# A change to a kernel

A Trainium2 kernel in Tile. Each change is traced through the code before it is run; then its result is given, and at the end why.

## The inputs

From the reference program:

~~~python
D_MODEL = 1024
BATCH = 1
SEQ = 2048
DEPTH = 1
DEC_BATCH = 1
DEC_SEQ = 32
PAST_LEN = 2048
CHUNK = 64
PAST_CHUNKS = 8
BAND = PAST_CHUNKS * CHUNK
W_LRU = D_MODEL // 2
LRU_BLOCKS = 8
LRU_BLOCK = W_LRU // LRU_BLOCKS
CONV_W = 4
RG_C = 8.0
HEAD_DIM = 64
W_ATT = D_MODEL // 2
N_HEADS = W_ATT // HEAD_DIM
MAX_REL = 256
PLE_DIM = 256
EPS = 1e-6
NEG = -1e30
IN_WIDTH = 2 * W_LRU + 4 * W_ATT
SPLITS = [W_LRU, 2 * W_LRU, 2 * W_LRU + W_ATT, 2 * W_LRU + 2 * W_ATT, 2 * W_LRU + 3 * W_ATT]
kernel_name = 'hybrid_rglru_chunkband_stream_step'
_drawn_inputs = setup_inputs
def setup_inputs(seed: int = 0) -> dict:
    key = jax.random.key(seed)
    ks = jax.random.split(key, 32)
    nrm = lambda k, s, sc: jax.random.normal(k, s, jnp.float32) * sc
    keep_s = min(BAND, PAST_LEN)
    u = jax.random.uniform(ks[20], (DEPTH, W_LRU), jnp.float32, 0.9, 0.999) ** (1.0 / RG_C)
    return {
        'x_prompt': nrm(ks[0], (BATCH, SEQ, D_MODEL), 1.0),
        'x_sample': nrm(ks[1], (DEC_BATCH, DEC_SEQ, D_MODEL), 1.0),
        'p_prompt': nrm(ks[2], (DEPTH, BATCH, SEQ, PLE_DIM), 1.0),
        'p_sample': nrm(ks[3], (DEPTH, DEC_BATCH, DEC_SEQ, PLE_DIM), 1.0),
        'cache_k': nrm(ks[4], (DEPTH, DEC_BATCH, keep_s, N_HEADS, HEAD_DIM), 1.0),
        'cache_v': nrm(ks[5], (DEPTH, DEC_BATCH, keep_s, N_HEADS, HEAD_DIM), 1.0),
        'state_conv': nrm(ks[6], (DEPTH, DEC_BATCH, CONV_W - 1, W_LRU), 1.0),
        'state_lru': nrm(ks[7], (DEPTH, DEC_BATCH, W_LRU), 0.5),
        'norm_g': 1.0 + nrm(ks[8], (DEPTH, D_MODEL), 0.01),
        'w_in': nrm(ks[9], (DEPTH, D_MODEL, IN_WIDTH), D_MODEL ** -0.5),
        'conv_w': nrm(ks[10], (DEPTH, CONV_W, W_LRU), CONV_W ** -0.5),
        'conv_b': nrm(ks[11], (DEPTH, W_LRU), 0.01),
        'gate_a_w': nrm(ks[12], (DEPTH, LRU_BLOCKS, LRU_BLOCK, LRU_BLOCK), LRU_BLOCK ** -0.5),
        'gate_a_b': nrm(ks[13], (DEPTH, W_LRU), 0.01),
        'gate_x_w': nrm(ks[14], (DEPTH, LRU_BLOCKS, LRU_BLOCK, LRU_BLOCK), LRU_BLOCK ** -0.5),
        'gate_x_b': nrm(ks[15], (DEPTH, W_LRU), 0.01),
        'lru_lambda': jnp.log(u / (1.0 - u)),
        'q_norm_g': 1.0 + nrm(ks[16], (DEPTH, HEAD_DIM), 0.01),
        'k_norm_g': 1.0 + nrm(ks[17], (DEPTH, HEAD_DIM), 0.01),
        'rel_bias': nrm(ks[18], (DEPTH, 2 * MAX_REL + 1, N_HEADS), 0.1),
        'w_out': nrm(ks[19], (DEPTH, W_LRU + W_ATT, D_MODEL), (W_LRU + W_ATT) ** -0.5),
        'ple_norm_g': 1.0 + nrm(ks[21], (DEPTH, D_MODEL), 0.01),
        'w_ple_gate': nrm(ks[22], (DEPTH, D_MODEL, D_MODEL), D_MODEL ** -0.5),
        'w_ple_proj': nrm(ks[23], (DEPTH, PLE_DIM, D_MODEL), PLE_DIM ** -0.5),
    }
def setup_inputs(seed=0):
    import zlib
    import numpy as np
    out = dict(_drawn_inputs(seed))
    spreads = {}
    factors = {'cache_k': 2.861,
     'norm_g': 5.959,
     'gate_a_b': 53.511,
     'gate_x_b': 34.258,
     'q_norm_g': 8.0,
     'k_norm_g': 5.711,
     'rel_bias': 8.0,
     'ple_norm_g': 64.0,
     'conv_b': 6.633}
    for name, (base, spread) in spreads.items():
        noise = np.random.default_rng([zlib.crc32(name.encode()), seed]).standard_normal(out[name].shape)
        drawn = base * np.exp(spread * noise) if base else spread * noise
        out[name] = __import__('jax').numpy.asarray(drawn.astype(out[name].dtype))
    for name, factor in factors.items():
        out[name] = (out[name] * factor).astype(out[name].dtype)
    return out
~~~

## The kernel

This version passes the check below. Parts that the changes do not touch are left out, as marked.

~~~python
import math
from contextlib import ExitStack, nullcontext
import concourse.bass as bass
import concourse.tile as tile
from concourse import mybir
from concourse._compat import with_exitstack
F32 = mybir.dt.float32
F16 = mybir.dt.float16
BF16 = mybir.dt.bfloat16
U32 = mybir.dt.uint32
AF = mybir.ActivationFunctionType
OP = mybir.AluOpType
AX = mybir.AxisListType
PSUM = bass.MemoryType.PSUM
DRAM = bass.MemoryType.DRAM
D = 1024
SEQ = 2048
NS = 32
NT = SEQ // 128
CW = 256
NCH = SEQ // CW
H = 8
HD = 64
# ... lines 24 to 26 left out
SAMPLE = -1
LAG, SP = 5, 3
# ... lines 29 to 36 left out
):
    nc = tc.nc
    def pool(name, bufs=1, space=None, stack=ctx, side="left"):
        kw = dict(name=name, bufs=bufs)
        if space is not DRAM:
            kw["side"] = side
        if space is not None:
            kw["space"] = space
        if space is not DRAM:
            kw["reuse_waits"] = "tile"
        return stack.enter_context(tc.tile_pool(**kw))
    cp = pool("const")
    dp = pool("dram", space=DRAM)
    sm = pool("small", bufs=2)
# ... lines 51 to 59 left out
    def floor2(dst, src):
        nc.vector.tensor_scalar(dst, src, 1e-30, None, op0=OP.max)
        nc.vector.tensor_scalar(dst.bitcast(U32), dst.bitcast(U32), EXPMASK, None, op0=OP.bitwise_and)
    ident, ones = cp.tile([128, 128], BF16, name="ident"), cp.tile([128, 128], BF16, name="ones")
# ... lines 64 to 79 stand in the diff
        nc.gpsimd.tensor_tensor(dst, dst, pw[:R, :n], op=OP.pow)
    def absmax(dst, src):
        nc.vector.tensor_reduce(dst, src, axis=AX.X if len(src.shape) == 2 else AX.XY, op=OP.max,
                                apply_absolute_value=True)
# ... lines 84 to 90 left out
    scP, nscP, iscP, ratS, sS, mbS, mgq = (c1(f"s{j}") for j in range(7))
    gkq0, gkqP, gkS = (c1(f"gkq{j}", HD) for j in range(3))
    gqS = gkq0
    xT_s = cp.tile([128, 16, NS], F16, name="xT_s")
    hl_s = cp.tile([128, 2, 4, NS], F16, name="hl_s")
    def rows(i):
        return NS if i == SAMPLE else 128
# ... lines 98 to 109 stand in the diff
    we_d = dp.tile([128, 2, 2, 2, 512], F16, name="wed")
    def w_max(absums, after=None):
        m = sm.tile([128, 1], F32, tag="m", name="m")
        nc.vector.tensor_reduce(m, absums, axis=AX.X, op=OP.max)
        ma = sm.tile([128, 1], F32, tag="ma", name="ma")
        all_max(ma, m, after)
        return ma
    def w_factors(ma, gcol, gsrc, u, u_mul):
        mul = 2.0 ** 14
        if gcol is not None:
            nc.vector.tensor_scalar(ma, ma, gb[:, gcol:gcol + 1], None, op0=OP.mult)
            mul = 2.0 ** 13
        r = sm.tile([128, 1], F32, tag="r", name="r")
        nc.vector.reciprocal(r, ma)
        nc.vector.tensor_scalar(u, ma, u_mul / mul, None, op0=OP.mult)
        sg = sm.tile([128, 8], F32, tag="sg", name="sg")
        if gcol is not None:
# ... lines 127 to 130 left out
    def split(hi, lo, src, s, hi_eng="pool"):
# ... lines 132 to 137 left out
        nc.vector.scalar_tensor_tensor(lo, src, s, hi, op0=OP.mult, op1=OP.subtract)
    def T(tag, shape, dtype, bufs, p):
        return p.tile(shape, dtype, tag=tag, name=tag, bufs=bufs)
    def bc(v, R, n=HD):
# ... lines 142 to 146 left out
    def products(ps, R, l, r, first, last):
        for j, (a, e) in enumerate(((0, 0), (0, 1), (1, 0))):
            if R == NS:
                m = nc.tensor.matmul(ps[j * NS:(j + 1) * NS], lhsT=l(a), rhs=r(e), start=first, stop=last)
            else:
                m = nc.tensor.matmul(ps[:R], lhsT=l(a), rhs=r(e), start=first and j == 0, stop=last and j == 2)
        return m
    def sum3(z, ps):
        nc.scalar.activation(z[:NS], ps[:NS], AF.Copy)
        for j in range(1, 3):
            nc.vector.tensor_tensor(z[:NS], ps[j * NS:(j + 1) * NS], z[:NS], op=OP.add)
    esr, esp, esl, es0 = ExitStack(), ExitStack(), ExitStack(), ExitStack()
    wp = pool("wbig", bufs=4, side="right")
    xtp = pool("xt", stack=esr, side="right")
    pv = pool("pv", stack=esr, side="right")
    pr = pool("pr", stack=esp, side="right")
    wlp = pool("wlp", stack=esl)
    lc = pool("lc", stack=esl)
# ... lines 165 to 173 stand in the diff
        all_max(gb[:, j:j + 1], gmax[:, j:j + 1])
    def Tp(tag, shape, dtype=F32, bufs=1):
        return (pv if tag in ("t512", "vTo", "ga") else pr).tile(shape, dtype, tag=tag, name=tag, bufs=bufs)
    xraw, xTa, xT = {}, {}, {}
# ... lines 178 to 181 left out
    def prep_x(i):
        R, x = rows(i), xraw.pop(i)
        xn = Tp("xn", [128, 2, D], F16)
        ssq = sm.tile([128, 1], F32, tag="ssq", name="ssq")
        nc.scalar.activation(xn[:R, 0], x[:R], AF.Square, scale=2.0 ** -8, accum_out=ssq[:R])
        rs = sm.tile([128, 1], F32, tag="rs", name="rs")
# ... lines 188 to 201 left out
    def load_w_in(b, sts):
        c0 = 1024 + b * 512 if b < 4 else (b - 4) * 512
# ... lines 204 to 207 left out
    def prep_w_in(b, sts):
# ... lines 209 to 212 left out
        with tc.high_priority():
            ma = w_max(a)
# ... lines 215 to 219 left out
    pj, last_mm = {}, []
    def proj(i, b):
        R = rows(i)
        ps = ps_p.tile([128, 512], F32, tag="p", name="psp")
        for k in range(8):
            m = products(ps, R, lambda a: xTa[i][:, a * 8 + k, :R], lambda e: wA[b][:, k, e], k == 0, k == 7)
        last_mm[:] = [m]
        if i == SAMPLE:
            z = Tp("t512", [128, 512], F32, 2)
            sum3(z, ps)
            ps = z
        pj[i, b] = ps
        POST[b](i)
    def head_norm(ps, R, mul, add):
        sq = Tp("t512", [128, 512], F32, 2)
        nc.scalar.activation(sq[:R], ps[:R], AF.Square)
        ssq = sm.tile([128, H], F32, tag="ssqh", name="ssqh")
        nc.vector.tensor_reduce(ssq[:R], heads(sq, R), axis=AX.X, op=OP.add)
        f = sm.tile([128, H], F32, tag="fh", name="fh")
        rstd(f[:R], ssq[:R], mul, add[:R], H)
        return f
    def post_k(i):
        R, ps = rows(i), pj.pop((i, 1))
        f = head_norm(ps, R, 2.0 ** -6, e_k)
        kf = Tp("t512", [128, 512], F32, 2)
        nc.vector.tensor_tensor(heads(kf, R), heads(ps, R), bc(f[:R], R), op=OP.mult)
        if i == SAMPLE or i >= NT - 4:
            ko = Tp("t512", [128, 512], F32, 2)
            nc.gpsimd.tensor_tensor(heads(ko, R), heads(kf, R), gain(gk_b, R), op=OP.mult)
            nc.sync.dma_start(out_sk if i == SAMPLE else out_pk[(i - NT + 4) * 128:(i - NT + 5) * 128, :], ko[:R])
        nc.gpsimd.tensor_tensor(heads(kf, R), heads(kf, R), gain(gkS if i == SAMPLE else gkqP, R), op=OP.mult)
        kN = Tp("kN", [128, H, 2, HD], F16)
        nc.scalar.activation(kN[:R, :, 0], heads(kf, R), AF.Copy)
# ... lines 253 to 259 stand in the diff
        qf = Tp("t512", [128, 512], F32, 2)
        nc.vector.tensor_tensor(heads(qf, R), heads(ps, R), bc(f[:R], R), op=OP.mult)
        if i == SAMPLE:
            nc.gpsimd.tensor_tensor(heads(qf, R), heads(qf, R), gain(gqS, R), op=OP.mult)
        qN = Tp("qN", [128, 2, 512], F16)
        nc.scalar.activation(qN[:R, 0], qf[:R], AF.Copy)
        nc.gpsimd.tensor_tensor(qN[:R, 1], qf[:R], qN[:R, 0], op=OP.subtract)
        t = Tp("qTo", [128, 8, 128], F16, 1)
        nc.sync.dma_start_transpose(out=t[:, :, :R], in_=qN[:R].rearrange("p a b -> p (a b)"))
        nc.sync.dma_start(q_d[i], t[:, :, :R])
    def post_v(i):
        R, ps = rows(i), pj.pop((i, 2))
        t = Tp("vTo", [128, 2, 512], F16, 2)
        nc.scalar.activation(t[:R, 0], ps[:R], AF.Copy, scale=2.0 ** -20)
        nc.vector.scalar_tensor_tensor(t[:R, 1], ps[:R], 2.0 ** -20, t[:R, 0], op0=OP.mult, op1=OP.subtract)
        if i == SAMPLE or i >= NT - 4:
# ... lines 276 to 282 stand in the diff
        nc.scalar.activation(sg[:R], ps[:R], AF.Sigmoid, scale=u_g[:R])
        t = Tp("ga", [128, 512], F32, 1)
        nc.vector.scalar_tensor_tensor(t[:R], ps[:R], u_g[:R], sg[:R], op0=OP.mult, op1=OP.mult)
        nc.sync.dma_start(ga_d[i], t[:R])
    POST = {0: post_q, 1: post_k, 2: post_v, 3: post_g}
    def stg_tile():
        return T("stg", [128, 2, 512], F32, 3, pr)
    def background():
        def load(src):
            st = stg_tile()
            nc.sync.dma_start(st, src)
            return st
        def cache(src, j):
            return src[0, 0, j * 256:(j + 1) * 256].rearrange("(t p) h d -> p t (h d)", p=128)
        def bound(src):
            m = sm.tile([128, 2], F32, tag="ckm", name="ckm")
            for j in range(2):
                st = load(cache(src, j))
                yield
# ... lines 302 to 308 stand in the diff
        absmax(mgq, gk_b)
        nc.vector.scalar_tensor_tensor(m, mgq, 8.0, m, op0=OP.mult, op1=OP.max)
        floor2(mbS, m)
        nc.vector.reciprocal(sS, mbS)
# ... lines 313 to 316 left out
        nc.vector.tensor_scalar(ratS, mbS, 2.0 ** -28, iscP, op0=OP.mult, op1=OP.mult)
# ... lines 318 to 320 left out
        for j in range(2):
            st = load(cache(cache_k, j))
            yield
            for d in range(2):
                src = st[:, d].rearrange("p (h d) -> p h d", h=H)
                kN = Tp("kN", [128, H, 2, HD], F16)
                nc.scalar.activation(kN[:, :, 0], src, AF.Copy, scale=sS)
# ... lines 328 to 334 stand in the diff
        nc.vector.tensor_copy(mbV, m)
        nc.vector.reciprocal(sV, mbV)
        nc.vector.tensor_scalar(sV, sV, 2.0 ** 14, None, op0=OP.mult)
        nc.vector.reciprocal(ratC, u_v)
        nc.vector.tensor_scalar(ratC, ratC, mbV, 2.0 ** -34, op0=OP.mult, op1=OP.mult)
        for j in range(2):
            st = load(cache(cache_v, j))
            yield
# ... lines 343 to 350 stand in the diff
        jobs = [(u_out[n], None, 0, 1.0, block(w_out[0], wo_d[n], n)) for n in range(2)]
        jobs += [(u_pg[n], 1, PG, 2.0 ** -11, block(w_ple_gate[0], wg_d[n], n)) for n in range(2)]
        jobs.append((u_pe, None, 0, 0.5, [(w_ple_proj[0, :, n * 512:(n + 1) * 512], we_d[:, n], 0) for n in range(2)]))
        for u, gcol, gsrc, um, parts in jobs:
            a = sm.tile([128, 4], F32, tag="absT", name="absT")
            def get(src):
                return load(src.rearrange("(k p) n -> p k n", p=128))
            nxt = get(parts[0][0])
            for j in range(len(parts)):
                st = nxt
                nxt = get(parts[(j + 1) % len(parts)][0])
# ... lines 362 to 369 stand in the diff
                if j + 1 < len(parts):
                    nxt = get(parts[j + 1][0])
                yield
                for k in range(2):
                    hl = Tp("hlA", [128, 2, 512], F16, 2)
                    s = sg[:, k0 + k:k0 + k + 1] if gcol is not None else sg[:, 0:1]
                    split(hl[:, 0], hl[:, 1], st[:, k], s)
                    nc.sync.dma_start(dst[:, k], hl)
    lt = []
    def TL(tag, shape, dtype=F32, bufs=1):
        return lt[0].tile(shape, dtype, tag=tag, name=tag, bufs=bufs)
    def TC(name, shape, dtype=F32):
        return lc.tile(shape, dtype, name=name)
    gw, gwl = (TC(n, [128, 2, 4, 128], F16) for n in ("gw", "gwl"))
    sx, bxs, cl, bnd, ug = TC("sx", [128, 4]), TC("bxs", [128, 4]), TC("cl", [128, 4]), TC("bnd", [128, 2, 4]), TC("ug", [128, 1])
    small = TC("small", [128, 32])
    def lru_factors():
        g4 = stg_tile()
# ... lines 388 to 414 left out
        gm = sm.tile([128, 1], F32, tag="mm", name="gm")
# ... lines 416 to 444 left out
    def l_proj(c, g):
        n = width(c)
        pt = ps_x.tile([128, 2, CW], F32, tag="x", name="psx")
        for j in range(2):
            i = 0
            for k in range(8):
                for a, e in ((0, 0), (0, 1), (1, 0)):
                    if c == SAMPLE:
                        rhs, o = xT_s[:, e * 8 + k], pt[:, j, :n]
                    else:
                        rhs = xT[c][:, :, e * 8 + k, :]
                        o = pt[:, j].rearrange("p (a b) -> p a b", a=2)
                    m = nc.tensor.matmul(o, lhsT=wl[j][:, k, a, g * 128:(g + 1) * 128], rhs=rhs, start=i == 0, stop=i == 23)
                    i += 1
        last_mm[:] = [m]
        if g == 0:
            b = "s" if c == SAMPLE else ""
            C[c] = {k: TL(k + b, [128, 4, n if b else CW], F32, nb) for k, nb in (("i4", 1 if b else 2), ("sl4", 1 if b else 2))}
        xl = TL("xl", [128, CW + 3])
        if c == 0:
            nc.vector.memset(xl[:, 0:3], 0.0)
        elif c == SAMPLE:
            nc.vector.tensor_copy(xl[:, 0:3], col[:, SCV + 3 * g:SCV + 3 * g + 3])
        else:
            nc.vector.tensor_copy(xl[:, 0:3], hist[g])
        nc.scalar.activation(xl[:, 3:3 + n], pt[:, 0, :n], AF.Copy, scale=u_xl)
        z = C[c]["sl4"][:, g, :n]
        nc.vector.tensor_scalar(z, pt[:, 1, :n], u_gl, None, op0=OP.mult)
        hb = small[:, (16 if c == SAMPLE else 0) + 3 * g:][:, :3] if c in (SAMPLE, NCH - 1) else \
            sm.tile([128, 3], F32, tag=f"hist{g}", name=f"hist{g}")
        nc.vector.tensor_copy(hb, xl[:, n:n + 3])
        if c != SAMPLE:
            hist[g] = hb
        xc = C[c]["i4"][:, g, :n]
        nc.gpsimd.tensor_scalar(xc, xl[:, 0:n], col[:, CWT + g:CWT + g + 1], col[:, CB + g:CB + g + 1],
                                op0=OP.mult, op1=OP.add)
        for k in range(1, 4):
            nc.vector.scalar_tensor_tensor(xc, xl[:, k:k + n], col[:, CWT + 4 * k + g:CWT + 4 * k + g + 1],
                                           xc, op0=OP.mult, op1=OP.add)
    def l_split(c, g):
        n = width(c)
        xc = C[c]["i4"][:, g, :n]
        X = TL("X", [128, 2, CW], F16, 2)
# ... lines 488 to 493 left out
    def l_gates(c, g):
        n = width(c)
        if g == 0:
            b = "s" if c == SAMPLE else ""
            for k in ("r4", "th4", "sq4"):
                C[c][k] = TL(k + b, [128, 4, n if b else CW])
        r, xc, i = (C[c][k][:, g, :n] for k in ("r4", "i4", "th4"))
        l_split(c, g)
        X = xs_l.pop((c, g))
        pt = ps_g.tile([128, 2, CW], F32, tag="g", name="psg")
        with tc.issue_after(last_mm[0].ins):
            for o in range(2):
                for w in (gw, gwl):
                    nc.tensor.matmul(pt[:, o, :n], lhsT=w[:, o, g], rhs=X[:, o, :n], start=w is gw, stop=w is gwl)
        for o in range(2):
            q, w = slice(o * 64, o * 64 + 64), slice((1 - o) * 64, (2 - o) * 64)
            nc.scalar.activation(r[q], pt[q, o, :n], AF.Sigmoid, scale=ug[q], bias=col[q, BA + g:BA + g + 1])
            nc.scalar.activation(i[q], pt[w, o, :n], AF.Sigmoid, scale=ug[w], bias=bxs[w, g:g + 1])
        nc.gpsimd.tensor_tensor(xc, i, xc, op=OP.mult)
    def l_tail(c):
# ... lines 514 to 533 left out
        nc.vector.tensor_tensor(z, t["i4"][:, :, :n], z, op=OP.mult)
        t["mm"] = sm.tile([128, 1], F32, tag="mm", name="mm")
        absmax(t["mm"], z)
# ... lines 537 to 543 stand in the diff
        if c == SAMPLE:
            split(hl_s[:, 0], hl_s[:, 1], m, s)
            return
        hl = TL("hl", [128, 2, 2, 4, 128], F16)
        m = m.rearrange("p g (t w) -> p t g w", t=2)
        for j in range(2):
# ... lines 550 to 562 stand in the diff
    def run(*gens):
        for g in gens:
            for _ in g:
                pass
    def staging():
        return [T("stw", [128, 2, 512], F32, 8, st0) for _ in range(4)]
# ... lines 569 to 575 left out
    nc.sync.dma_start(gq_b, bass.AP(tensor=gains.tensor, offset=gains.offset, ap=[[0, 128], [1, HD]]))
    nc.sync.dma_start(gk_b, bass.AP(tensor=gains.tensor, offset=gains.offset + HD, ap=[[0, 128], [1, HD]]))
    with tc.issue_after(prep_x(0).ins):
# ... lines 579 to 585 left out
    ext_d = dp.tile([H, 511], F32, name="ext_d")
# ... lines 587 to 616 left out
    proj(0, 2)
    proj(2, 0)
    prep_x(3)
    prep_w_in(4, stg[4])
    proj(1, 2)
    proj(2, 2)
# ... lines 623 to 625 left out
    proj(3, 1)
    lru_factors()
    es_lt = es0.pop_all()
    proj(3, 0)
    prep_w_in(3, stg[3])
    es_lt.close()
    lt.append(pool("lt", stack=esl))
    ls = l_steps(0)
    for i, b in ((3, 2), (0, 3), (1, 3), (2, 3), (3, 3)):
# ... lines 635 to 640 stand in the diff
            load_x(2 * c)
        elif n == 4:
            prep_x(2 * c)
# ... lines 644 to 649 left out
    prep_x(5)
    lss = l_steps(SAMPLE)
    for c in range(2, NCH - 2):
# ... lines 653 to 683 stand in the diff
        pass
    load_x(2 * c + 2)
# ... lines 686 to 706 stand in the diff
    def load_w(src, name):
        t = wp.tile([128, 8, 2, 512], F16, tag="w", name=name)
# ... lines 709 to 726 stand in the diff
    ao = pool("ao")
# ... lines 728 to 743 stand in the diff
            if i == SAMPLE:
                for e in range(2):
                    nc.sync.dma_start(t[r * 64:(r + 1) * 64, e, :, :NS], q_d[i][e * 64:(e + 1) * 64])
            else:
                nc.sync.dma_start(t[r * 64:(r + 1) * 64], q_d[i].rearrange("(e d) j n -> d e j n", e=2))
        qT[i] = t
# ... lines 750 to 779 stand in the diff
        return [tuple(u + p + 2 * j for j in range(m)) for u in range(0, H, 2 * m) for p in range(2)]
    def unit_parts(i, u):
        hs, W = unit_heads(i)[u], 128 * (min(i, 4) + 1)
        if i == SAMPLE:
            return [(h, NS, slice(j * NS, (j + 1) * NS), 0) for j, h in enumerate(hs)], 512 + NS, 640
        return [(h, 128, slice(0, 128), j * W) for j, h in enumerate(hs)], W, W * len(hs)
    def u_scores(i, u):
        ks = keys_of(i)
        ps = ps_s.tile([128, 640], F32, tag="s", name="pss")
# ... lines 789 to 799 stand in the diff
        if i == SAMPLE:
            S = biasS[u]
            nc.vector.scalar_tensor_tensor(S[:, :W], ps[:, :W], ratS, S[:, :W], op0=OP.mult, op1=OP.add)
            nc.vector.tensor_reduce(mx, S[:, :W], axis=AX.X, op=OP.max)
        else:
            S = T("S", [128, 640], F32, 3, ch)
            for j, (h, _, _, c0) in enumerate(parts):
                nc.vector.tensor_tensor_reduce(out=S[:, c0:c0 + W], in0=ps[:, c0:c0 + W], in1=bias[:, h, 640 - W:],
                                               op0=OP.add, op1=OP.max, scale=1.0, scalar=-3e38, accum_out=mx[:, j:j + 1])
        nb = sm.tile([128, m], F32, tag=f"nb{m}", name="nb", bufs=3)
        nc.vector.tensor_scalar(nb, mx, nscP, LN1024, op0=OP.mult, op1=OP.add)
        for j in range(m):
            e, c0 = (u, 0) if i == SAMPLE else parts[j][0::3]
            nc.scalar.activation(S[:, c0:c0 + W], S[:, c0:c0 + W], AF.Exp, bias=nb[:, j:j + 1], scale=scP,
                                 accum_out=sums[i][:, e:e + 1])
        units[i, u] = S
    def u_split(i, u):
        P = units[i, u]
        parts, W, WP = unit_parts(i, u)
        W = W if i == SAMPLE else WP
        hl = T("Phl", [128, 1280], F16, 3, ch)
        v = hl[:, :2 * WP].rearrange("p (a b) -> p a b", a=2)
        if W < WP:
            nc.gpsimd.memset(v[:, :, W:], 0.0)
        if u % 2:
            nc.gpsimd.tensor_scalar(v[:, 0, :W], P[:, :W], 1.0, 1.0, op0=OP.mult, op1=OP.mult)
        else:
            nc.scalar.activation(v[:, 0, :W], P[:, :W], AF.Copy)
        nc.vector.tensor_tensor(v[:, 1, :W], P[:, :W], v[:, 0, :W], op=OP.subtract)
        t = T("PT", [128, 10, 128], F16, 4, ch)
        nc.sync.dma_start_transpose(out=t[:, :WP // 64], in_=hl[:, :2 * WP])
        units[i, u] = t
    def u_pv(i, u):
        t, ks = units.pop((i, u)), keys_of(i)
        nk = len(ks)
        parts, _, WP = unit_parts(i, u)
# ... lines 836 to 844 stand in the diff
                for m, (a, e) in enumerate(((0, 0), (0, 1), (1, 0))):
                    for h, _, rw, c0 in together:
                        o0 = (u if i == SAMPLE else h) * HD
                        nc.tensor.matmul(o[rw, o0:o0 + HD], lhsT=t[:n, a * (WP // 128) + c0 // 128 + j, rw],
                                         rhs=v[:n, e, h * HD:h * HD + HD], start=first and m == 0, stop=last and m == 2)
    def halves(src, R, mb, tag, W, p, bufs):
        m = sm.tile([128, 1], F32, tag="hm", name="hm")
        absmax(m[:R], src[:R])
        floor2(mb[:R], m[:R])
        r = sm.tile([128, 1], F32, tag="hr", name="hr")
        nc.vector.reciprocal(r[:R], mb[:R])
        nc.vector.tensor_scalar(r[:R], r[:R], 2.0 ** 14, None, op0=OP.mult)
        n = T(f"{tag}n", [128, 2 * W], F16, 1, p)
        split(n[:R, :W], n[:R, W:], src[:R], r[:R])
        t = T(f"{tag}T", [128, W // 64, 128], F16, bufs, p)
        nc.sync.dma_start_transpose(out=t[:, :, :R], in_=n[:R])
        return t
    S = {}
    def a_out(i):
        R, o = rows(i), acc.pop(i)
# ... lines 865 to 870 left out
            nc.vector.scalar_tensor_tensor(a2, acc.pop("cache")[:, :2 * HD], ratC, a2, op0=OP.mult, op1=OP.add)
# ... lines 872 to 880 left out
        mb = sm.tile([128, 1], F32, tag="amb", name="amb", bufs=4)
        S[i] = {"A": halves(at_, R, mb, "A", 512, ao, 2), "mb": mb}
    def o_load(i):
        R, s = rows(i), S.setdefault(("o", i), {})
        h = T("h", [128, D], F32, 3, ot)
        p = T("p", [128, 256], F32, 1, ot)
        nc.sync.dma_start(h[:R], x_sample[0] if i == SAMPLE else x_prompt[0, i * 128:(i + 1) * 128, :])
        nc.sync.dma_start(p[:R], p_sample[0, 0] if i == SAMPLE else p_prompt[0, 0, i * 128:(i + 1) * 128, :])
        if i == SAMPLE:
            s["L"] = hl_s
        else:
            s["L"] = T("L", [128, 2, 4, 128], F16, 2, ot)
            nc.sync.dma_start(s["L"], hl_d[i])
        s["h"] = h
        mb = sm.tile([128, 1], F32, tag="pmb", name="pmb")
        s["pT"] = halves(p, R, mb, "p", 256, ot, 2)
        cP = sm.tile([128, 1], F32, tag="cP", name="cP", bufs=3)
        nc.vector.tensor_scalar(cP[:R], mb[:R], u_pe[:R], 2.0 ** -14, op0=OP.mult, op1=OP.mult)
        s["cP"] = cP
    def o_out(i):
        R, s = rows(i), S["o", i]
# ... lines 902 to 904 left out
        nc.vector.tensor_scalar(cA[:R, 0], cAf[:R], s["mb"][:R], None, op0=OP.mult)
        nc.vector.tensor_scalar(cA[:R, 1], cLf[:R], mbL[:R, lc_:lc_ + 1], None, op0=OP.mult)
        h, L = s["h"], s["L"]
        for j in (1, 0):
            for half in range(2):
# ... lines 910 to 915 left out
                if i == SAMPLE:
                    z = T("gt", [128, 512], F32, 3, ot)
# ... lines 918 to 920 left out
                if half == 1 and j == 0:
                    hn = T("hn", [128, 2, D], F16, 1, ot)
                    ssq = sm.tile([128, 1], F32, tag="ssq", name="ssq")
                    nc.scalar.activation(hn[:R, 0], h[:R], AF.Square, scale=2.0 ** -8, accum_out=ssq[:R])
                    rs = sm.tile([128, 1], F32, tag="rs", name="rs")
                    rstd(rs[:R], ssq[:R], 2.0 ** -14, EPS * 2.0 ** -20)
                    split(hn[:R, 0], hn[:R, 1], h[:R], rs[:R], "act")
                    hT = T("hT", [128, 16, 128], F16, 2, ot)
                    nc.sync.dma_start_transpose(out=hT[:, :, :R], in_=hn[:R].rearrange("p a b -> p (a b)"))
                    s["hT"] = hT
# ... lines 931 to 945 stand in the diff
            gt, z = (T("gt", [128, 512], F32, 3, ot)[:, :W] for _ in range(2))
            if i == SAMPLE:
                sum3(gt, pg)
                sum3(z, pp)
                pg, pp = gt, z
            nc.scalar.activation(gt[:R], pg[:R, :W], AF.Tanh, scale=u_pg[half][:R])
            nc.scalar.activation(z[:R], pp[:R, :W], AF.Copy, scale=s["cP"][:R])
# ... lines 953 to 967 stand in the diff
                    o_load(order[n + 1])
            next(o, None)
            prev = o_gate(i)
# ... lines 971 to 989 stand in the diff
            sums[i] = sm.tile([128, H], F32, tag="sums", name="sums")
        u_scores(i, u)
        if prev_u is not None:
            u_split(*prev_u)
# ... lines 994 to 1012 stand in the diff
                next(fl)
                used[0] += 1
# ... lines 1015 to 1021 stand in the diff
                load_kv(i + 1)
    u_split(*prev_u)
# ... lines 1024 to 1029 stand in the diff
    import numpy as np
    def cols(a, n):
        return np.ascontiguousarray(np.asarray(a).reshape(n, -1, 128).transpose(2, 0, 1).reshape(128, -1))
    a = {k: np.ascontiguousarray(inputs[k]) for k in (
# ... lines 1034 to 1036 left out
    a['cols'] = np.ascontiguousarray(np.concatenate([
        cols(inputs['norm_g'], 1), cols(inputs['ple_norm_g'], 1), cols(inputs['conv_w'], 4),
        cols(inputs['conv_b'], 1), cols(inputs['gate_a_b'], 1), cols(inputs['gate_x_b'], 1),
        cols(inputs['lru_lambda'], 1), sc, cols(inputs['state_lru'], 1)], axis=1))
    a['gains'] = np.ascontiguousarray(np.stack([np.asarray(inputs['q_norm_g'])[0], np.asarray(inputs['k_norm_g'])[0]]))
    a['rel_bias'] = np.ascontiguousarray(np.asarray(inputs['rel_bias'])[0].T)
    return a
_OUTS = [(1, 2048, 1024), (1, 32, 1024), (512, 512), (512, 512), (32, 512), (32, 512), (128, 32)]
def kernel(**inputs):
# ... lines 1046 to 1052 left out
    for name, a in _layout(inputs).items():
        arrays[f"in_{name}_dram"] = a
        args.append(nc.dram_tensor(f"in_{name}_dram", a.shape, _mybir.dt.from_np(a.dtype), kind="ExternalInput").ap())
    for i, shape in enumerate(_OUTS):
        args.append(nc.dram_tensor(f"out_{i}_dram", shape, _mybir.dt.float32, kind="ExternalOutput").ap())
# ... lines 1058 to 1060 left out
    yp, ys, pk, pv, sk, sv, small = (r.results[0][f"out_{i}_dram"] for i in range(len(_OUTS)))
# ... lines 1062 to 1067 left out
~~~

## The check

Each version is built for the chip and then run in the instruction-level simulator with its race detector on. The run must end, and the outputs must be finite and agree with the reference within bounds. A version can fail by a data race, a semaphore race, a deadlock, NaN or inf, wrong values, a read of memory that it has not written, or a refusal by the build. The simulator fills memory that was never written with NaN and refuses most reads of bytes that still belong to an earlier tile. Tile gives a tile its slot at its first write; tiles of one tag take their slots in the order in which the code first writes them, while other ready work may be reordered; a deadlock over slots is found when the kernel is built. The race detector takes semaphore waits and drains, with what follows from them, as order. Queue order serves between TensorE's matmuls and transposes, except in the row-tile case below; on another engine it does not order a compute instruction's write after an earlier compute instruction's read, whatever the distance. It also counts as data races, when nothing orders them, two engines on one PSUM bank and 32-partition quadrant, reads included; two matmuls from different row tiles of one tiling mode into one bank and quadrant; and two Pool instructions in which different Q7 cores both read or both write the same 16 partitions, the cores being counted from each operand's start partition. A wait on an engine's compute instruction covers its earlier compute instructions. Most reads of SBUF or PSUM bytes last written under another tensor's name are refused, padding included.

## Change 1, to the kernel above

~~~diff
--- before.py
+++ after.py
@@ -64,16 +64,15 @@
     nc.vector.memset(ones, 1.0)
     nc.gpsimd.affine_select(out=ident, in_=ones, compare_op=OP.is_equal, fill=0.0, base=0, pattern=[[-1, 128]],
                             channel_multiplier=1)
-    psum_of = []
-    def all_max(dst, src, after=None, ring=0):
+    def all_max(dst, src, after=None):
         p2 = sm.tile([128, 1], F32, tag="p2", name="p2")
         floor2(p2, src)
         dg = sm.tile([128, 128], BF16, tag="dg", name="dg", bufs=1)
         nc.vector.tensor_scalar(dg, ident, p2, None, op0=OP.mult)
-        ps = psum_of[ring]()
+        ps = ps_m.tile([128, 128], F32, tag="m", name="psm")
         with tc.issue_after(after.ins) if after else nullcontext():
-            nc.tensor.matmul(ps[:, :128], lhsT=ones, rhs=dg, start=True, stop=True)
-        nc.vector.tensor_reduce(dst, ps[:, :128], axis=AX.X, op=OP.max)
+            nc.tensor.matmul(ps, lhsT=ones, rhs=dg, start=True, stop=True)
+        nc.vector.tensor_reduce(dst, ps, axis=AX.X, op=OP.max)
     def rstd(dst, ssq, mul, add, n=1):
         R = dst.shape[0]
         nc.gpsimd.tensor_scalar(dst, ssq, mul, add, op0=OP.mult, op1=OP.add)
@@ -98,12 +97,11 @@
     def spool(name, shape, dtype, sample):
         return [dp.tile(shape, dtype, name=f"{name}{t}") for t in range(NT)] + [dp.tile(sample, dtype, name=f"{name}s")]
     q_d = spool("qd", [128, 8, 128], F16, [128, 8, NS])
-    k_d = spool("kd", [128, H, 128], F16, [128, H, NS])
-    v_d = spool("vd", [128, 2, 512], F16, [NS, 2, 512])
+    kv_d = spool("kvd", [128, 2, 1024], F16, [128, 2, 1024])
     ga_d = spool("gad", [128, 512], F32, [NS, 512])
     hl_d = [dp.tile([128, 2, 4, 128], F16, name=f"hld{t}") for t in range(NT)]
-    kc_d = [dp.tile([128, H, 128], F16, name=f"kcd{j}") for j in range(4)]
-    vc_d = [dp.tile([128, 2, 512], F16, name=f"vcd{j}") for j in range(4)]
+    kc_d = [dp.tile([128, 2, 1024], F16, name=f"kcd{j}") for j in range(4)]
+    bias_d = dp.tile([128, H, 640], F32, name="biasd")
     att_s = dp.tile([NS, 512], F32, name="attds")
     wo_d = [dp.tile([128, 8, 2, 512], F16, name=f"wod{j}") for j in range(2)]
     wg_d = [dp.tile([128, 8, 2, 512], F16, name=f"wgd{j}") for j in range(2)]
@@ -165,9 +163,8 @@
     st0 = pool("st0", stack=es0)
     ps_p = pool("ps_p", bufs=3, space=PSUM, stack=esr, side="right")
     ps_x = pool("ps_x", bufs=3, space=PSUM, stack=esl)
-    ps_g = pool("ps_g", bufs=2, space=PSUM, stack=esl)
-    psum_of.append(lambda: ps_p.tile([128, 512], F32, tag="p", name="psm"))
-    psum_of.append(lambda: ps_x.tile([128, 2, CW], F32, tag="x", name="psm").rearrange("p a b -> p (a b)"))
+    ps_g = pool("ps_g", bufs=1, space=PSUM, stack=esl)
+    ps_m = pool("ps_m", bufs=1, space=PSUM, stack=esl)
     absmax(gmax[:, 0:1], col[:, G:G + 8])
     absmax(gmax[:, 1:2], col[:, PG:PG + 8])
     for j in range(2):
@@ -253,7 +250,7 @@
         nc.vector.tensor_tensor(kN[:R, :, 1], heads(kf, R), kN[:R, :, 0], op=OP.subtract)
         t = Tp("kTo", [128, H, 128], F16, 1)
         nc.sync.dma_start_transpose(out=t[:, :, :R], in_=kN[:R].rearrange("p a b d -> p (a b d)"))
-        nc.sync.dma_start(k_d[i], t[:, :, :R])
+        nc.sync.dma_start(kv_d[i][:, 0].rearrange("p (h n) -> p h n", h=H)[:, :, :R], t[:, :, :R])
     def post_q(i):
         R, ps = rows(i), pj.pop((i, 0))
         f = head_norm(ps, R, 2.0 ** -30, e_q)
@@ -276,7 +273,7 @@
             vo = Tp("t512", [128, 512], F32, 2)
             nc.scalar.activation(vo[:R], ps[:R], AF.Copy, scale=u_v[:R])
             nc.sync.dma_start(out_sv if i == SAMPLE else out_pv[(i - NT + 4) * 128:(i - NT + 5) * 128, :], vo[:R])
-        nc.sync.dma_start(v_d[i], t[:R])
+        nc.sync.dma_start(kv_d[i][:R, 1], t[:R].rearrange("p a b -> p (a b)"))
     def post_g(i):
         R, ps = rows(i), pj.pop((i, 3))
         sg = Tp("t512", [128, 512], F32, 2)
@@ -302,7 +299,8 @@
                 absmax(m[:, j:j + 1], st)
             nc.vector.tensor_tensor(m[:, 0:1], m[:, 0:1], m[:, 1:2], op=OP.max)
             a = sm.tile([128, 1], F32, tag="cka", name="cka")
-            yield
+            for _ in range(4):
+                yield
             all_max(a, m[:, 0:1], last_mm[0])
             return a
         m = yield from bound(cache_k)
@@ -328,7 +326,7 @@
                 nc.vector.scalar_tensor_tensor(kN[:, :, 1], src, sS, kN[:, :, 0], op0=OP.mult, op1=OP.subtract)
                 t = Tp("kTo", [128, H, 128], F16, 1)
                 nc.sync.dma_start_transpose(out=t, in_=kN.rearrange("p a b d -> p (a b d)"))
-                nc.sync.dma_start(kc_d[2 * j + d], t)
+                nc.sync.dma_start(kc_d[2 * j + d][:, 0], t.rearrange("p a b -> p (a b)"))
                 yield
         m = yield from bound(cache_v)
         mbV, sV = c1("mbV"), c1("sV")
@@ -343,8 +341,18 @@
             for d in range(2):
                 t = Tp("vTo", [128, 2, 512], F16, 2)
                 split(t[:, 0], t[:, 1], st[:, d], sV)
-                nc.sync.dma_start(vc_d[2 * j + d], t)
+                nc.sync.dma_start(kc_d[2 * j + d][:, 1], t.rearrange("p a b -> p (a b)"))
                 yield
+        for h in range(H):
+            bq = stg_tile().rearrange("p a b -> p (a b)")[:, :384]
+            nc.sync.dma_start(bq, bass.AP(tensor=ext_d.tensor, offset=ext_d.offset + 511 * h, ap=[[1, 128], [1, 384]]))
+            yield
+            b = stg_tile().rearrange("p a b -> p (a b)")[:, :640]
+            nc.gpsimd.tensor_scalar(b[:, 256:], bq[:, ::-1], iscP, 1.0, op0=OP.mult, op1=OP.mult)
+            nc.scalar.activation(b[:, 0:256], b[:, 256:257].to_broadcast([128, 256]), AF.Copy)
+            nc.gpsimd.memset(b[0:64, 576:640], -1e30)
+            nc.gpsimd.memset(b[64:128, 0:64], -1e30)
+            nc.sync.dma_start(bias_d[:, h], b)
         def block(src, dst, n):
             c = slice(n * 512, n * 512 + 512)
             return [(src[k * 256:(k + 1) * 256, c], dst[:, 2 * k:2 * k + 2], 2 * k) for k in range(4)]
@@ -362,8 +370,10 @@
                 yield
                 junk = Tp("hlA", [128, D], BF16, 2)
                 nc.scalar.activation(junk, st.rearrange("p a b -> p (a b)"), AF.Abs, accum_out=a[:, j:j + 1])
+            for _ in range(4):
+                yield
+            ma = w_max(a[:, :len(parts)], last_mm[0])
             yield
-            ma = w_max(a[:, :len(parts)], last_mm[0])
             sg = w_factors(ma, gcol, gsrc, u, um)
             for j, (_, dst, k0) in enumerate(parts):
                 st = nxt
@@ -537,7 +547,7 @@
     def l_halves(c):
         n, t = width(c), C.pop(c)
         m, mb = t["sl4"][:, :, :n], mbL[:, c % (NCH + 1):][:, :1]
-        all_max(mb, t["mm"], last_mm[0], 1)
+        all_max(mb, t["mm"], last_mm[0])
         s = sm.tile([128, 1], F32, tag="ms", name="ms")
         nc.vector.reciprocal(s, mb)
         nc.vector.tensor_scalar(s, s, 2.0 ** 14, None, op0=OP.mult)
@@ -550,13 +560,16 @@
             split(hl[:, j, 0], hl[:, j, 1], m[:, j], s)
             nc.sync.dma_start(hl_d[2 * c + j], hl[:, j])
     def l_steps(c):
-        for g in range(4):
-            l_proj(c, g)
+        for g in range(5):
+            if g < 4:
+                l_proj(c, g)
             yield
-            l_gates(c, g)
+            if g:
+                l_gates(c, g - 1)
             yield
+        yield
         l_tail(c)
-        for _ in range(5):
+        for _ in range(7):
             yield
         l_halves(c)
         yield
@@ -635,6 +648,7 @@
         next(ls)
         proj(i, b)
         next(ls)
+    lp = None
     bg = background()
     def x_pair(n, c):
         if n == 1:
@@ -653,31 +667,33 @@
         steps = [(i, b) for i in (2 * c, 2 * c + 1) for b in (1, 0, 2, 3)]
         lp, ls = ls, l_steps(c - 1)
         for n, (i, b) in enumerate(steps):
-            if c == 2:
-                next(lp, None)
             next(ls, None)
             proj(i, b)
             next(ls, None)
+            next(lp, None)
+            if c == 2:
+                next(lp, None)
             next(bg, None)
-            if n % 2:
-                next(bg, None)
+            next(bg, None)
             if c == SP and n == 0:
                 load_x(SAMPLE)
                 prep_x(SAMPLE)
-            if c == SP and 3 <= n < 7:
-                proj(SAMPLE, (1, 0, 2, 3)[n - 3])
+            if c == SP and 4 <= n < 8:
+                proj(SAMPLE, (1, 0, 2, 3)[n - 4])
             if c == SP + 1:
                 next(lss, None)
                 next(lss, None)
             x_pair(n, c + 1)
     c = NCH - 2
-    ls = l_steps(c - 1)
-    for n, (i, b) in enumerate(((12, 1), (12, 0), (13, 1), (13, 0))):
-        next(ls)
-        proj(i, b)
-        next(ls)
-        next(bg, None)
-        next(lss, None)
+    def dense(lp, ls, steps):
+        for t in steps:
+            next(ls, None)
+            if t is not None:
+                proj(*t)
+            next(ls, None)
+            next(lp, None)
+    lp, ls = ls, l_steps(c - 1)
+    dense(lp, ls, ((12, 1), (12, 0), (13, 1), (13, 0)))
     for _ in bg:
         pass
     for _ in lss:
@@ -686,21 +702,20 @@
     prep_x(2 * c + 2)
     load_x(2 * c + 3)
     prep_x(2 * c + 3)
+    for g in (lp, ls):
+        next(g, None)
+        next(g, None)
     lp, ls = ls, l_steps(c)
-    for i, b in ((12, 2), (None, 0), (13, 2), (14, 1)):
-        next(ls)
-        next(lp, None)
-        if i is not None:
-            proj(i, b)
-        next(ls)
-        next(lp, None)
-    lp, ls = ls, l_steps(c + 1)
-    for i, b in ((14, 0), (15, 1), (15, 0), (14, 2)):
-        next(ls)
-        next(lp, None)
-        proj(i, b)
-        next(ls)
-        next(lp, None)
+    dense(lp, ls, ((12, 2), None, (13, 2), None, (14, 1)))
+    lp2, lp, ls = lp, ls, l_steps(c + 1)
+    next(lp)
+    next(lp)
+    dense(lp2, ls, (None, (14, 0), None, (15, 1), None))
+    run(lp2)
+    next(ls)
+    next(ls)
+    proj(15, 0)
+    run(lp)
     for j in range(2):
         nc.vector.tensor_scalar(cAf[:, j:j + 1], u_v, u_out[j], 2.0 ** 6, op0=OP.mult, op1=OP.mult)
         nc.vector.tensor_scalar(cLf[:, j:j + 1], u_out[j], 2.0 ** -14, None, op0=OP.mult)
@@ -709,18 +724,13 @@
         for k in range(0, 8, 2):
             nc.sync.dma_start(t[:, k:k + 2], src[:, k:k + 2])
         return t
-    wO = {"o0": load_w(wo_d[0], "o0")}
     esp.close()
-    next(ls)
+    proj(14, 2)
     proj(15, 2)
-    next(ls)
-    proj(12, 3)
-    wO["o1"] = load_w(wo_d[1], "o1")
-    for _ in ls:
-        pass
+    run(ls)
     nc.sync.dma_start(out_small, small)
     esl.close()
-    rest = [(13, 3), (14, 3), (15, 3)]
+    rest = [(12, 3), (13, 3), (14, 3), (15, 3)]
     bp = pool("bias")
     at = pool("at")
     ch = pool("ch")
@@ -728,16 +738,19 @@
     ps_s = pool("ps_s", bufs=2, space=PSUM)
     ps_o = pool("ps_o", bufs=1, space=PSUM)
     units, acc, sums = {}, {}, {}
-    kT, vT, qT, sgT = {}, {}, {}, {}
+    kv, qT, sgT = {}, {}, {}
     def load_kv(key):
+        t = kv[key] = T("kv", [128, 2, 1024], F16, 6, at)
+        src = kc_d[key[1]] if isinstance(key, tuple) else kv_d[key]
         if key == SAMPLE:
-            k, v = T("kTs", [128, H, NS], F16, 1, at), T("vTs", [NS, 2, 512], F16, 1, at)
+            nc.sync.dma_start(t[:, 0], src[:, 0])
+            nc.sync.dma_start(t[:NS, 1], src[:NS, 1])
         else:
-            k, v = T("kT", [128, H, 128], F16, 6, at), T("vT", [128, 2, 512], F16, 6, at)
-        sk, sv = (kc_d[key[1]], vc_d[key[1]]) if isinstance(key, tuple) else (k_d[key], v_d[key])
-        nc.sync.dma_start(k, sk)
-        nc.sync.dma_start(v, sv)
-        kT[key], vT[key] = k, v
+            nc.sync.dma_start(t, src)
+    def k_of(key):
+        return kv[key][:, 0].rearrange("p (h n) -> p h n", h=H)
+    def v_of(key):
+        return kv[key][:, 1].rearrange("p (e n) -> p e n", e=2)
     def load_q(i):
         t = T("qT", [128, 2, 8, 128], F16, 2, at)
         for r in range(2):
@@ -750,30 +763,21 @@
     def load_sg(i):
         sgT[i] = T("ga", [128, 512], F32, 1, ao)
         nc.sync.dma_start(sgT[i][:rows(i)], ga_d[i])
-    for j in range(4):
-        load_kv(("c", j))
-    load_kv(SAMPLE)
-    load_q(SAMPLE)
     bias = T("bias", [128, H, 640], F32, 1, bp)
-    for h in range(H):
-        bq = T("S", [128, 640], F32, 3, ch)[:, :384]
-        nc.sync.dma_start(bq, bass.AP(tensor=ext_d.tensor, offset=ext_d.offset + 511 * h,
-                                      ap=[[1, 128], [1, 384]]))
-        nc.gpsimd.tensor_scalar(bias[:, h, 256:], bq[:, ::-1], iscP, 1.0, op0=OP.mult, op1=OP.mult)
-    nc.vector.tensor_copy(bias[:, :, 0:256], bias[:, :, 256:257].to_broadcast([128, H, 256]))
-    nc.gpsimd.memset(bias[0:64, :, 576:640], -1e30)
-    nc.gpsimd.memset(bias[64:128, :, 0:64], -1e30)
-    for i in range(2):
-        load_kv(i)
     load_q(0)
+    load_kv(0)
+    for h in range(0, H, 2):
+        nc.sync.dma_start(bias[:, h:h + 2], bias_d[:, h:h + 2])
+    load_kv(1)
+    wO = {"o0": load_w(wo_d[0], "o0")}
     def keys_of(i):
         if i == SAMPLE:
-            return [(kT["c", j], vT["c", j], 128) for j in range(4)] + [(kT[SAMPLE], vT[SAMPLE], NS)]
-        return [(kT[j], vT[j], 128) for j in range(max(0, i - 4), i + 1)]
+            return [(("c", j), 128) for j in range(4)] + [(SAMPLE, NS)]
+        return [(j, 128) for j in range(max(0, i - 4), i + 1)]
     def s_bias(u):
         S = T("S", [128, 640], F32, 3, ch)
         for j in range(4):
-            nc.sync.dma_start(S[j * NS:(j + 1) * NS, :512 + NS], bias[:NS, 2 * j + u, :512 + NS])
+            nc.sync.dma_start(S[j * NS:(j + 1) * NS, :512 + NS], bias_d[:NS, 2 * j + u, :512 + NS])
         return S
     def unit_heads(i):
         m = {SAMPLE: 4, 1: 2}.get(i, 1)
@@ -789,11 +793,12 @@
         q = qT[i]
         parts, W, WP = unit_parts(i, u)
         for together in [parts] if i == SAMPLE else [[p] for p in parts]:
-            for j, (k, _, n) in enumerate(ks):
+            for j, (key, n) in enumerate(ks):
+                k = k_of(key)
                 for a in range(2):
                     for h, R, rw, c0 in together:
                         c = slice(c0 + j * 128, c0 + j * 128 + n)
-                        nc.tensor.matmul(ps[rw, c], lhsT=q[:, h % 2, a * 4 + h // 2, :R], rhs=k[:, h, :n],
+                        last_mm[0] = nc.tensor.matmul(ps[rw, c], lhsT=q[:, h % 2, a * 4 + h // 2, :R], rhs=k[:, h, :n],
                                          start=a == 0, stop=a == 1)
         m = 1 if i == SAMPLE else len(parts)
         mx = sm.tile([128, m], F32, tag=f"mx{m}", name="mx", bufs=3)
@@ -836,9 +841,10 @@
         if u == 0:
             acc[i] = ps_o.tile([128, 512], F32, tag="o", name="pso")
             if i == SAMPLE:
-                acc["cache"] = psum_of[0]()
+                acc["cache"] = ps.tile([128, 512], F32, tag="o", name="psc")
         for together in [parts] if i == SAMPLE else [[p] for p in parts]:
-            for j, (_, v, n) in enumerate(ks):
+            for j, (key, n) in enumerate(ks):
+                v = v_of(key)
                 o = acc["cache"] if i == SAMPLE and j < 4 else acc[i]
                 first = j == 0 or (i == SAMPLE and j == 4)
                 last = j == nk - 1 or (i == SAMPLE and j == 3)
@@ -931,15 +937,15 @@
                 yield
     def o_gate(i):
         R, s = rows(i), S.pop(("o", i))
-        end = i == NT - 1
-        for c0, W in ((0, 512), (512, 256), (768, 256)) if end else ((0, 512), (512, 512)):
+        end = i == SAMPLE
+        for c0, W in ((0, 512), (512, 512)):
             half, c, o = c0 // 512, slice(c0, c0 + W), slice(c0 % 512, c0 % 512 + W)
             pg = ps.tile([128, 512], F32, tag="o", name="psg")
             pp = ps.tile([128, 512], F32, tag="o", name="pse")
             w = wO[f"g{half}"]
             for k in range(8):
                 products(pg[:, :W], R, lambda a: s["hT"][:, a * 8 + k, :R], lambda e: w[:, k, e, o], k == 0, k == 7)
-                if k == 3 and W == 512:
+                if k == 3:
                     yield
             for k in range(2):
                 products(pp[:, :W], R, lambda a: s["pT"][:, a * 2 + k, :R], lambda e: wE[:, half, k, e, o], k == 0, k == 1)
@@ -953,15 +959,14 @@
             nc.vector.scalar_tensor_tensor(gt[:R], gt[:R], 1.0, z[:R], op0=OP.add, op1=OP.mult)
             (nc.vector if end else nc.gpsimd).tensor_tensor(gt[:R], gt[:R], s["h"][:R, c], op=OP.add)
             nc.sync.dma_start(y_sample[0, :, c] if i == SAMPLE else y_prompt[0, i * 128:(i + 1) * 128, c], gt[:R])
-            if not (end and c0 == 512):
-                yield
-    order = [SAMPLE] + list(range(NT))
+            yield
+    order = list(range(NT)) + [SAMPLE]
     done, used = [], [0]
     def fill():
         prev = iter(())
         for n, i in enumerate(order):
             o = o_out(i)
-            for which in (0, 1, 0, 1, 0, 1, 0, 1):
+            for which in (0, 0, 1, 0, 1, 0, 1, 1):
                 next(prev if which else o, None)
                 yield
                 if which == 0 and n + 1 < len(order) and S["o", i].get("hT") is None and not S.get(("o", order[n + 1])):
@@ -971,19 +976,17 @@
         while next(prev, 0) != 0:
             yield
         yield
-    slots = [(i, u) for i in order for u in range(len(unit_heads(i)))]
+    slots = [(i, u) for i in range(NT) for u in range(len(unit_heads(i)))]
     pv_q, prev_u, fl = [], None, None
-    sums[SAMPLE] = sm.tile([128, H], F32, tag="sums", name="sums")
     def flush_pv(n):
         i, u = pv_q.pop(0)
         u_pv(i, u)
         if u + 1 == len(unit_heads(i)):
             a_out(i)
             done.append(n)
-            if i + 1 < NT:
-                load_sg(order[order.index(i) + 1])
-    biasS = [s_bias(u) for u in range(2)]
-    load_sg(SAMPLE)
+            if i != SAMPLE:
+                load_sg(order[i + 1])
+    load_sg(0)
     for n, (i, u) in enumerate(slots):
         nu = len(unit_heads(i))
         if u == 0:
@@ -994,19 +997,21 @@
             pv_q.append(prev_u)
         prev_u = (i, u)
         if rest:
-            if n % 3 == 1:
-                proj(*rest.pop(0))
+            if n % 2:
+                with tc.issue_after(last_mm[0].ins):
+                    proj(*rest.pop(0))
+            if n == 3:
+                wO["o1"] = load_w(wo_d[1], "o1")
         elif fl is None:
-            if SAMPLE in S:
-                esr.close()
-                wgp, ot = pool("wgp", side="right"), pool("ot", side="right")
-                ps = pool("ps", bufs=3, space=PSUM, side="right")
-                o_load(SAMPLE)
-                for j in range(2):
-                    wO[f"g{j}"] = load_w(wg_d[j], f"g{j}")
-                wE = wgp.tile([128, 2, 2, 2, 512], F16, name="wE")
-                nc.sync.dma_start(wE, we_d)
-                fl = fill()
+            esr.close()
+            wgp, ot = pool("wgp", side="right"), pool("ot", side="right")
+            ps = pool("ps", bufs=3, space=PSUM, side="right")
+            o_load(0)
+            wO["g0"] = load_w(wg_d[0], "g0")
+            wO["g1"] = load_w(wg_d[1], "g1")
+            wE = wgp.tile([128, 2, 2, 2, 512], F16, name="wE")
+            nc.sync.dma_start(wE, we_d)
+            fl = fill()
         else:
             ready = 8 * sum(1 for m in done if n - m >= 3) - used[0]
             for _ in range(min(ready, 2 if ready > 8 else 1)):
@@ -1015,7 +1020,7 @@
         if len(pv_q) >= LAG:
             with tc.high_priority(offset=0):
                 flush_pv(n)
-        if i != SAMPLE and i + 1 < NT:
+        if i + 1 < NT:
             if u == nu // 2:
                 load_q(i + 1)
             if u == nu - 2 and i >= 1:
@@ -1024,6 +1029,22 @@
     pv_q.append(prev_u)
     while pv_q:
         flush_pv(len(slots))
+    load_q(SAMPLE)
+    for j in range(4):
+        load_kv(("c", j))
+    load_kv(SAMPLE)
+    biasS = [s_bias(u) for u in range(2)]
+    sums[SAMPLE] = sm.tile([128, H], F32, tag="sums", name="sums")
+    for _ in range(4):
+        next(fl)
+    for u in range(2):
+        u_scores(SAMPLE, u)
+        u_split(SAMPLE, u)
+        pv_q.append((SAMPLE, u))
+    for _ in range(4):
+        next(fl)
+    while pv_q:
+        flush_pv(0)
     for _ in fl:
         pass
 def _layout(inputs):
~~~

### Trace

**1. Inventory, in diff order.**
- `all_max`: loses `ring`; its PSUM tile is now `ps_m`, tag "m".
- DRAM: `k_d`/`v_d` become `kv_d` [128,2,1024], sample included; `kc_d` absorbs `vc_d`; `bias_d` is new.
- PSUM pools: `ps_g` 2 to 1, `ps_m` 1 added.
- `post_k`, `post_v`, cache loops: write planes 0 and 1.
- `background`: longer delays; new bias loop on "stg".
- `l_steps`: gates one group late, later tail and halves.
- Main loop and `dense`: new interleaving, tags i4, sl4, r4, "x", "mm".
- Tail: `o0` loaded later, `rest` has four entries.
- Attention: tag "kv" with 6 slots, accessors `k_of`/`v_of`, bias from DRAM, `acc["cache"]` from `ps`, SAMPLE last.
- Output: `end` is SAMPLE, new `fill` pattern.

**2. PSUM banks.** Early: `ps_p` 3 + `ps_x` 3 + `ps_g` 1 + `ps_m` 1 = 8. Attention: `ps_s` holds [128,640] fp32 = 2560 B, two banks, times 2 = 4; `ps_o` 1; `ps_p` 3, total 8. After `esr.close()` at n=8, `ps` takes the three. The four `rest` projections go at n=1,3,5,7, so none remains. `all_max` has no caller after `esl.close()`: `bg`, `lss` and all halves are run before it. The shape [128,128] fits one bank.

**3. Bias loop.** `bq` is 384 columns; the source's last index is 127+383=510, inside 511. `b[:, 256:]` is 384 wide, and `b[:, 0:256]` is filled by ScalarE from column 256. All 640 columns are written. Could two Pool writes with different Q7 cores collide? The memset on `b[64:128, 0:64]` touches columns the Pool `tensor_scalar` did not, and overlaps the ScalarE write, which itself waited for that `tensor_scalar`. The memset on `b[0:64, 576:640]` starts at partition 0 as the earlier write does, so cores match. The stg slot returns only after the DMA to `bias_d[:, h]`. Two of three slots are used per head. This is ordered.

**4. Chain counts.** `l_steps` call numbers: projections at 1,3,5,7; gates at 4,6,8,10; tail at 12; halves at 19. `l_steps(0)` gets 10 calls in its first loop. At c=2, n=0, `ls` takes 1 and 2 and `lp` takes 11 and 12, so tail(0) precedes gates(1,0) at call 4. Middle trip c=4: `lp` enters at 16, halves(2) at n=2; chain 3 has its tail at n=5. sl4 has two slots, chains 2 and 3. SAMPLE uses its own "s" tags. "mm": SAMPLE and chain 4 hold two slots until halves(4) in the first `dense`, then `for _ in lss`. No third is open.

**5. Last chains.** Chain 5 has 8 calls, then 2 more, so 10. In the second `dense`, gates(6,0) occur at item 1 just before tail(5). Is r4, with one slot, a deadlock? r4(6) waits for tail(5), which uses nothing from chain 6, and ready work may be reordered. It is only a delay.

**6. Third `dense`.** `lp2` is chain 5 at 15, chain 6 is at 12. l_proj(7,0) asks for sl4 while sl4(5) lives until halves(5), call 19, item 3. Projections (7,0), (7,1), (7,2) can fill all three "x" slots and (7,3) then stalls. Does halves(5) depend on it? Its `all_max` matmul is placed after `last_mm[0]`, which at item 3 is proj(15,1), not l_proj(7,3). proj(15,1) uses `ps_p`, `xTa[15]` and the long loaded `wA[1]`; `ps_m` is separate from "x". No edge leads back from the stalled work, so no cycle appears. "mm" for chain 7 comes after halves(5) freed one.

**7. Projections and weights.** Tiles 12 to 15 each get blocks 1, 0, 2 and, in `rest`, 3. `proj(14,2)` and `proj(15,2)` come after `esp.close()`, but `post_v` takes "vTo" and "t512" from `pv`, which lives until `esr`. `o0` and `o1` need freed "w" slots; blocks 0, 1, 2 are finished. g0 and g1 follow block 3 at n=8.

**8. Prompt keys and values.** `kv_d[i]` for i=0..15: `post_k` writes all 1024 of plane 0 since R=128; `post_v` writes plane 1. Live keys at i: i-4..i plus i+1, six tiles, six slots; at u=6 the last PV of i-1 has been flushed. `kc_d` planes are fully written too. Each tile is loaded before its use.

**9. SAMPLE at the end.** In the loop `used` is at most 8*15=120. Four plus four further `next(fl)` reach 128 at most, still inside tile 15, so `o_out(SAMPLE)` follows `a_out(SAMPLE)`. `order[15+1]` is SAMPLE for `load_sg`. `acc["cache"]` takes one of three `ps` slots; a suspended `o_gate` can hold one, and the PV does not depend on it. `biasS` reads `bias_d[:NS, .., :544]`, all written.

**10. SAMPLE keys.** Writer: `kv_d[i][:, 0].rearrange("p (h n) -> p h n", h=H)[:, :, :R]` with R=32. Per partition, head h gets columns 128h..128h+31: 8*32=256 of 1024 elements. No other line printed writes `kvds` plane 0. Reader: `nc.sync.dma_start(t[:, 0], src[:, 0])`, all 1024 elements, so 768 per partition were never written. Formerly the sample shape [128,8,NS] was exactly filled. Does anything shield it? The value plane is limited on both sides by `[:NS, 1]`; the key plane has no such limit. The matmul takes `k[:, h, :n]` with n=32 and does not consume the NaN columns, so scores stay right. Yet the DMA itself reads unwritten DRAM. The check names a read of memory the version has not written. `u_split` even clears `v[:, :, W:]` before its transposing DMA, although PV uses only `t[:n]` for those keys.

**11. Weighing.** The source of step 10 is unwritten on every schedule, and it is met at the final `load_kv(SAMPLE)`. The slot stall of step 6 forms no printed cycle. The doubt is whether a plain copy of DRAM filler, never computed on, is refused; outputs would otherwise be finite and right. The forecast is a refusal for an unwritten read at the SAMPLE key load.

Verdict before the run: it reads memory that it has not written, or goes out of bounds (chance of passing: 36 in 100).

### Result

The version produced NaN or inf.

~~~text
NonfiniteError: kvds_137 has 98304 nan elements, 75%
~~~

## Trying a fix

Step 10 found it: `kvds_137` is the sample tile of `kv_d`, and 98304 is 128 partitions times 768 unwritten elements, 75% of key plane 0. The load in `load_kv` must name only the `NS` written columns per head; `k[:, h, :n]` needs no more.

~~~diff
--- before.py
+++ after.py
@@ -744,5 +744,5 @@
         src = kc_d[key[1]] if isinstance(key, tuple) else kv_d[key]
         if key == SAMPLE:
-            nc.sync.dma_start(t[:, 0], src[:, 0])
+            nc.sync.dma_start(k_of(key)[:, :, :NS], src[:, 0].rearrange("p (h n) -> p h n", h=H)[:, :, :NS])
             nc.sync.dma_start(t[:NS, 1], src[:NS, 1])
         else:
~~~

The read now has the same shape as the write in `post_k`, 8 heads of 32 columns, and the score matmuls take exactly those columns. `kv[key]` is set before `k_of(key)` is called, and no slot or bank count changes. The main risk is a race that the refusal hid, in the late SAMPLE attention. The build has already shown no slot deadlock, so a pass is likelier. Chance of passing: 73 in 100.

The patched version passed the check.

The run confirms that limiting the sample key load to the written columns is enough, and that the feared race is not reported; the patched version was not run on a chip. The patch cures the fault: the 768 filler elements per partition are no longer read, and no order is added. It gives up the one contiguous run per partition of that load, now 8 runs of 32. No other printed place needs mending.

## Why change 1 failed

The deciding rule comes from the check and the printed message: unwritten memory holds NaN, and this simulator rejects it when a plain DMA copy reads it from DRAM as float. Before the change the sample tile had the shape `[128, H, NS]`, which its writer filled completely, so loading the whole tile was safe.

A chip would not be harmed. The score matmul takes `k[:, h, :n]` with n = 32, so the stray columns are copied but never enter arithmetic. That follows from the code and was not run.

The trace in hindsight. Step 10 decided the case and holds. The announced form did not: step 11 is false in "a refusal for an unwritten read", since the version ended in a non-finite error. Its doubt, "whether a plain copy of DRAM filler, never computed on, is refused", is settled: such a copy is rejected as non-finite.

A deadlock over slots is found when the kernel is built, and the failing version was built and reached the simulator, so the slot stall of step 6 formed no deadlock. The patch does not touch the code of that step.

To carry over. When a change gives a short tile the full tile's DRAM shape, multiply out what its writer fills and compare that with every element its reload reads. Under this check even a DMA copy of unwritten DRAM bytes, read as float, that no arithmetic uses is rejected as NaN.
